# A change to a kernel

A Trainium2 kernel in raw Bass. Each change is traced through the code before it is run; then its result is given, and at the end why.

## The inputs

From the reference program:

~~~python
D_MODEL = 1024
BATCH = 1
SEQ = 256
DEPTH = 1
CHUNK = 64
Q_BLOCK = 128
POOL_WINDOWS = (2, 4, 8, 16)
N_POOL_GROUPS = len(POOL_WINDOWS)
POOL_WIDTH = D_MODEL // 2
POOL_GROUP = POOL_WIDTH // N_POOL_GROUPS
N_HEADS = 4
HEAD_DIM = D_MODEL // 16
V_HEAD_DIM = 2 * HEAD_DIM
QK_WIDTH = N_HEADS * 2 * HEAD_DIM
ATTN_WIDTH = N_HEADS * V_HEAD_DIM
ROT_DIM = HEAD_DIM // 4
ROPE_THETA = 500000.0
N_BRANCHES = 2
IN_WIDTH = POOL_WIDTH + 2 * QK_WIDTH + ATTN_WIDTH + N_BRANCHES * D_MODEL
N_EXPERTS = 32
TOP_K = 4
D_EXPERT = D_MODEL
SWIGLU_LIMIT = 7.0
SWIGLU_ALPHA = 1.702
NORM_EPS = 1e-6
kernel_name = "hybrid_pool_diffattn_moe_block"
_drawn_inputs = setup_inputs
def setup_inputs(seed: int = 0) -> dict:
    key = jax.random.key(seed)
    ks = jax.random.split(key, 26)
    f32 = jnp.float32
    nrm = lambda k, shape, sc: jax.random.normal(k, shape, f32) * sc
    L, D, E, F = DEPTH, D_MODEL, N_EXPERTS, D_EXPERT
    return {
        "x": nrm(ks[0], (BATCH, SEQ, D), 1.0),
        "mix_norm_g": 1.0 + nrm(ks[1], (L, D), 0.05),
        "w_in": nrm(ks[2], (L, D, IN_WIDTH), D ** -0.5),
        "b_branch_gate": nrm(ks[3], (L, N_BRANCHES * D), 0.02),
        "pool_w": nrm(ks[4], (L, N_POOL_GROUPS, POOL_GROUP, POOL_GROUP), POOL_GROUP ** -0.5),
        "pool_scale": 1.0 + nrm(ks[5], (L, POOL_WIDTH), 0.1),
        "pool_up": nrm(ks[6], (L, POOL_WIDTH, D), POOL_WIDTH ** -0.5),
        "q_norm_g": 1.0 + nrm(ks[7], (L, HEAD_DIM), 0.05),
        "k_norm_g": 1.0 + nrm(ks[8], (L, HEAD_DIM), 0.05),
        "lambda_q1": nrm(ks[9], (L, HEAD_DIM), 0.1),
        "lambda_k1": nrm(ks[10], (L, HEAD_DIM), 0.1),
        "lambda_q2": nrm(ks[11], (L, HEAD_DIM), 0.1),
        "lambda_k2": nrm(ks[12], (L, HEAD_DIM), 0.1),
        "subln_g": 1.0 + nrm(ks[13], (L, V_HEAD_DIM), 0.05),
        "attn_up": nrm(ks[14], (L, ATTN_WIDTH, D), ATTN_WIDTH ** -0.5),
        "w_out": nrm(ks[15], (L, D, D), D ** -0.5),
        "ffn_norm_g": 1.0 + nrm(ks[16], (L, D), 0.05),
        "router_w": nrm(ks[17], (L, D, E), D ** -0.5),
        "router_b": nrm(ks[18], (L, E), 0.01),
        "exp_w_gate": nrm(ks[19], (L, E, D, F), D ** -0.5),
        "exp_b_gate": nrm(ks[20], (L, E, F), 0.02),
        "exp_w_up": nrm(ks[21], (L, E, D, F), D ** -0.5),
        "exp_b_up": nrm(ks[22], (L, E, F), 0.02),
        "exp_w_down": nrm(ks[23], (L, E, F, D), F ** -0.5),
        "exp_b_down": nrm(ks[24], (L, E, D), 0.02),
    }
def setup_inputs(seed=0):
    import zlib
    import numpy as np
    out = dict(_drawn_inputs(seed))
    spreads = {}
    factors = {'b_branch_gate': 3.16,
     'lambda_k1': 5.419,
     'exp_b_gate': 7.054,
     'exp_b_up': 8.0,
     'exp_b_down': 6.691}
    for name, (base, spread) in spreads.items():
        noise = np.random.default_rng([zlib.crc32(name.encode()), seed]).standard_normal(out[name].shape)
        drawn = base * np.exp(spread * noise) if base else spread * noise
        out[name] = __import__('jax').numpy.asarray(drawn.astype(out[name].dtype))
    for name, factor in factors.items():
        out[name] = (out[name] * factor).astype(out[name].dtype)
    return out
~~~

## The kernel

This version passes the check below. Parts that the changes do not touch are left out, as marked.

~~~python
from contextlib import ExitStack
import numpy as np
import concourse.bass as bass
from concourse import mybir
ALU = mybir.AluOpType
ACT = mybir.ActivationFunctionType
AX = mybir.AxisListType
F32 = mybir.dt.float32
F32R = mybir.dt.float32r
BF16 = mybir.dt.bfloat16
I32 = mybir.dt.int32
P = 128
D = 1024
S = 256
NT = S // P
NC = D // P
# ... lines 17 to 23 left out
E = 32
TOPK = 4
# ... lines 26 to 28 left out
LAM_INIT = 0.8 - 0.6
MASKED = -1e30
NEVER = 3e38
HALF = 512
SLOTS = 8
PIECE = NC * HALF
# ... lines 35 to 41 stand in the diff
HOLD = 2 * PIECE
ARENA = HOLD + 10896
C_IDENT, C_TRI, C_ONES, C_IOTA, C_INV, C_COS, C_SIN, C_MINUS, C_WIDTH = 0, 128, 256, 384, 448, 512, 528, 544, 545
R_MIXG, R_BGATE, R_PSCALE, R_SUBLN, R_FFNG, R_ROWS = 0, 32, 48, 52, 53, 61
def shape_constants():
    c = np.zeros((P, C_WIDTH), np.float32)
# ... lines 48 to 55 left out
    ang = np.arange(S, dtype=np.float32)[:, None] * inv[None, :]
# ... lines 57 to 60 left out
def build(nc, A, consts, out):
    with ExitStack() as ctx:
        def sb(name, shape, dt=F32):
            return ctx.enter_context(nc.sbuf_tensor(name, shape, dt))
        def sem(name):
            return ctx.enter_context(nc.semaphore(name))
        ps = ctx.enter_context(nc.psum_tensor("ps", [P, 8, HALF], F32))
# ... lines 68 to 73 left out
        small = sb("small", [P, 256])
# ... lines 75 to 77 left out
        ident = con[:, C_IDENT:C_IDENT + P]
# ... lines 79 to 121 left out
        xt = part(NT * D).rearrange("p (t d) -> p t d", t=NT)
        qk_tok = xt.rearrange("p t (w c) -> p w t c", w=2)
        rw = part(NC * E).rearrange("p (c e) -> p c e", c=NC)
        rb = part(E)
        four_rows = part(E)
        part_logit = part(S)
# ... lines 128 to 132 left out
        m_split = pair(places["gate"], places["gate"] + NC * S, NC)
# ... lines 134 to 142 left out
        junk2 = h_in_flat
        assert taken[0] == places["q"]
        x2T = part(NC * S).rearrange("p (c s) -> p c s", c=NC)
        taken[0] = places["q"]
        h_got = part(HALF)
        act_flat = part(HALF)
        actT = part(NC * BLOCK).rearrange("p (c h s) -> p c h s", c=4, h=2)
        y_e = part(HALF)
        left, expo, logit, combf, ranks = [act_flat[:, NT * E * i:NT * E * (i + 1)].rearrange("p (t e) -> p t e", t=NT)
                                           for i in range(5)]
        act_out = act_flat
# ... lines 154 to 162 left out
        next_e = rounded(places["expert"], P).rearrange("p (h s) -> p h s", h=2)
# ... lines 164 to 174 left out
        top = sb("top", [P, NT, 8])
        four = sb("four", [P, NT, 8])
# ... lines 177 to 182 left out
        ss = small[:, 0:2]
        rstd = small[:, 2:4]
        qss = small[:, 8:40].rearrange("p (i g) -> p i g", i=4)
        qrs = small[:, 40:72].rearrange("p (i g) -> p i g", i=4)
        lam2 = small[:, 136:138]
        neglam = small[:, 138:139]
        mx = small[:, 140:144].rearrange("p (b m) -> p b m", b=2)
        den = small[:, 200:216].rearrange("p (u m) -> p u m", m=2)
        rden = small[:, 216:224]
        ratio = small[:, 224:232]
        oeps = small[:, 232:240]
        phalf = small[:, 240:244]
        var = small[:, 244:246]
        qeps = small[:, 246:248]
        oss = small[:, 152:160]
        ors = small[:, 160:168]
        hgate = small[:, 168:184]
        subln8 = small[:, 184:185]
# ... lines 201 to 206 stand in the diff
                  + [(lamv[:, i, :], A[n][0:1, :].broadcast_to([P, HD]))
                     for i, n in enumerate(("lambda_q1", "lambda_q2", "lambda_k1", "lambda_k2"))]
                  + [(poolw, A["pool_w"][0].rearrange("g c d -> c g d")),
                     (rw, A["router_w"][0].rearrange("(c p) e -> p c e", p=P)),
                     (rb, A["router_b"][0:1, :].broadcast_to([P, E]))])
        rows = [(R_MIXG, A["mix_norm_g"].rearrange("l (c p) -> (l c) p", p=P)),
# ... lines 213 to 279 left out
        wo_done = sem("wo_done")
        x2_ready = sem("x2_ready")
        x2_sq = sem("x2_sq")
        x2_var = sem("x2_var")
        x2_std = sem("x2_std")
        x2_root = sem("x2_root")
# ... lines 286 to 291 stand in the diff
        x2T_even = sem("x2T_even")
        x2T_odd = sem("x2T_odd")
        x2T_last = sem("x2T_last")
        part_done = sem("part_done")
        part_moved = sem("part_moved")
        counts_ready = sem("counts_ready")
        four_ready = sem("four_ready")
# ... lines 299 to 304 left out
        pick_ready = sem("pick_ready")
# ... lines 306 to 310 left out
        act_ready = sem("act_ready")
# ... lines 312 to 314 left out
        hg_ready = sem("hg_ready")
        h_turned = sem("h_turned")
        act_T = sem("act_T")
# ... lines 318 to 330 left out
        def cut(w, half):
            return w[:, :, HALF * half:HALF * (half + 1)]
        front = ([w_in[:, :, 512 + 512 * i:1024 + 512 * i] for i in range(3)] + [w_in[:, :, 0:512]]
                 + [w_in[:, :, 2048 + 512 * i:2560 + 512 * i] for i in range(2)]
                 + [whole(A["pool_up"][0])]
                 + [w_in[:, :, 3072 + 512 * i:3584 + 512 * i] for i in range(2)]
                 + [whole(A["attn_up"][0])] + [cut(w_out, 0), cut(w_out, 1)])
# ... lines 338 to 345 stand in the diff
            return LAND + SPLIT.index(n) % HIS
        GB1, WO1 = GB_P + 1, WO_P + 1
        ORDER = [GB1 % LAND, H_SLOT, AUP_P % LAND, hi_slot(AUP_P), WO_P % LAND, hi_slot(WO_P), WO1 % LAND, hi_slot(WO1)]
        LEFT_BY = [None, GB1, AUP_P, WO_P, WO1]
        assert sorted(ORDER) == list(range(SLOTS))
        seat = [ORDER.index(k) for k in range(SLOTS)]
# ... lines 352 to 357 left out
        def split_slot(n, wide=False):
            return tuple(as_chunks(ap, wide) for ap in split_piece(n))
        def hold(k):
            if k == 0:
                return hold_front.rearrange("p (h x) -> p h x", h=2)
            return ring[:, 2 * (k - 1):2 * k, :]
        def hold_chunks(k):
            return hold(k).rearrange("p h (c n) -> p h c n", c=4)
        def landings(k):
# ... lines 367 to 376 stand in the diff
            if n < PAIR:
                return divmod(n, MATRICES)
            return ((E - 2, 0), (E - 2, 1), (E - 1, 0), (E - 1, 1), (E - 2, 2), (E - 1, 2))[n - PAIR]
        h_split = tuple(ring_r[seat[H_SLOT]][:, NC * S * i:NC * S * (i + 1)].rearrange("p (c s) -> p c s", c=NC)
                        for i in range(2))
        PARTS = 4
        def lo_count(n, q):
            return PARTS * SPLIT.index(n) + q + 1
# ... lines 385 to 401 left out
        def front_piece_free(eng, n):
# ... lines 403 to 407 left out
            else:
                eng.wait_ge(wo_done, wo_count(1, n - WO_P))
        @block.sync
        def _(sp):
            def load_matrix(r, base, n):
# ... lines 413 to 425 left out
                expert = base + in_pass
                name = ("exp_w_gate", "exp_w_up", "exp_w_down")[m]
                if not halved(n):
                    src = A[name][0].rearrange("e (p r) n -> p e (r n)", p=P)[:, bass.ds(expert, 1), :]
                    sp.dma_start(hold(k).rearrange("p h x -> p (h x)"),
                                 src.rearrange("p e x -> p (e x)")).then_inc(matrix_in[k], 16)
                    return
                by_half = "e (h p c) n -> p e h c n" if m == 2 else "e (p h c) n -> p e h c n"
                src = A[name][0].rearrange(by_half, p=P, h=2)[:, bass.ds(expert, 1)].rearrange("p e h c n -> p h (e c n)")
                sp.dma_start(hold(k)[:, 0, :], src[:, 0, :]).then_inc(matrix_in[k], 16)
                if halved(n) and not at_start:
                    sp.wait_ge(piece_done, of_round + both_halves)
                if n not in TAIL:
                    sp.dma_start(hold(k)[:, 1, :], src[:, 1, :]).then_inc(lower_in[k], 16)
                    return
                for signal, (c0, c1) in zip(tail_before if n == DOWN30 else tail_last, TAIL[n]):
                    sp.dma_start(hold(k)[:, 1, D * c0:D * c1], src[:, 1, D * c0:D * c1]).then_inc(signal, 16)
# ... lines 443 to 450 left out
            sp.dma_start(xt[:, 0, :], A["x"][0, 0:P, :]).then_inc(x_in[0], 16)
            r0, src = rows[0]
            sp.dma_start(prow[r0:r0 + src.shape[0], :], src).then_inc(mix_in, 16)
            sp.dma_start(xt[:, 1, :], A["x"][0, P:S, :]).then_inc(x_in[1], 16)
# ... lines 455 to 457 left out
            for n, src in enumerate(front):
# ... lines 459 to 465 left out
                sp.dma_start(front_slot(n, wide=src.shape[1] == 4), src).then_inc(slot_in[n % LAND], 16)
                if n == PUP_P + LAND:
                    for k, name in enumerate(("exp_b_gate", "exp_b_up", "exp_b_down")):
                        for row in range(4):
                            half = row // 2
                            sp.dma_start(bias_raw[E * row:E * (row + 1), k, :],
                                         A[name][0][:, HALF * half:HALF * (half + 1)]).then_inc(bias_in, 16)
                if n == GB_P + 1:
                    sp.wait_ge(qk_T, 4)
                    for t in range(NT):
                        sp.dma_start(xt[:, t, :], A["x"][0, P * t:P * (t + 1), :]).then_inc(x_again, 16)
# ... lines 477 to 495 left out
        def _(pe):
            mm, tr = nc.tensor.matmul, nc.tensor.transpose
            ALL = slice(None)
            def piece_wait(n):
                pe.wait_ge(slot_in[n % LAND], 16 * (n // LAND + 1))
            def split_wait(n, q):
                pe.wait_ge(w_hi, PARTS * SPLIT.index(n) + q + 1)
                pe.wait_ge(w_lo, lo_count(n, q))
            def mm3(dst, a, b, start, stop):
                mm(dst, a[0], b[1], start=start, stop=False)
                mm(dst, a[1], b[0], start=False, stop=False)
                return mm(dst, a[0], b[0], start=False, stop=stop)
            def both(ops, *at):
                return tuple(ap[at] for ap in ops)
# ... lines 510 to 518 left out
            tr(ps[:, 6, 0:NC], prow[0:NC, :], ident[0:NC, 0:NC]).then_inc(cols_T, 1)
# ... lines 520 to 526 left out
            def spread_norm():
                pe.wait_ge(rows_in, 16 * 4)
                tr(ps[:, 1, R_BGATE:R_ROWS], prow[R_BGATE:R_ROWS, :],
                   ident[R_BGATE:R_ROWS, R_BGATE:R_ROWS]).then_inc(cols_T, 1)
# ... lines 531 to 571 left out
            def by_channel(s, piece, cc):
                strip_start(s)
                columns = slice(P * cc, P * (cc + 1))
# ... lines 575 to 657 left out
            for t in range(NT):
                pe.wait_ge(o_normed, t + 1)
                for h in range(HEADS):
                    last = tr(ps[:, 2 + t, P * h:P * (h + 1)], otok[:, t, VD * h:VD * (h + 1)], ident)
# ... lines 662 to 667 left out
            def early_logits():
                pe.wait_ge(rw_ready, 1)
                pe.wait_ge(x2T_even, 2)
                for c in range(4):
                    last = mm(ps[E * c:E * (c + 1), 4, 0:S], rw[:, c, :], x2T[:, c, :], start=True, stop=True)
                last.then_inc(part_done, 1)
            def project(t, half):
                for m in range(NC):
                    if t == 0 and half == 0:
                        pe.wait_ge(m_hi, m + 1)
# ... lines 678 to 699 stand in the diff
                    mm(ps[:, bank, :], bias_rows[:, 0, 0:P], bias_rows[:, 1, :], start=True, stop=True)
            def start_from_residual(t, half):
                mm(ps[:, 2 * t + half, :], ident, xt[:, t, HALF * half:HALF * (half + 1)], start=True, stop=True)
            project(0, 0)
            project(1, 0)
# ... lines 705 to 723 stand in the diff
            mm(ps[:, 5, 0:E], tri, chosen[:, 0, :], start=True, stop=True)
            mm(ps[:, 5, E:2 * E], ones, chosen[:, 0, :], start=True, stop=False)
            mm(ps[:, 5, E:2 * E], tri, chosen[:, 1, :], start=False, stop=True).then_inc(rank_done, 1)
# ... lines 727 to 733 stand in the diff
                    for half in range(2):
                        last = mm(ps[BLOCK * half:BLOCK * (half + 1), 6, :], pick[:, t, :],
                                  h2[:, t, HALF * half:HALF * (half + 1)], start=(t == 0), stop=(t == NT - 1))
                last.then_inc(gathered, 1)
            def turn(bank, src):
                for c in range(4):
                    last = tr(ps[:, bank, P * c:P * (c + 1)], src[:, P * c:P * (c + 1)], ident)
                return last
            def scatter(y, weights, signal=None):
                for t in range(NT):
                    for half in range(2):
                        rows = slice(BLOCK * half, BLOCK * (half + 1))
                        last = mm(ps[:, 2 * t + half, :], weights[rows, P * t:P * (t + 1)], y[rows, :],
# ... lines 747 to 755 stand in the diff
                    elif halved(n) and n not in TAIL:
                        pe.wait_ge(lower_in[at], r * (16 * lowers(at, MATRICES * E)) + step * (16 * lowers(at, PASS))
                                   + 16 * lowers(at, n + 1))
                    for c in range(4):
                        if half == 1 and n in TAIL:
                            for landed, (c0, _c1) in zip(tail_before if n == DOWN30 else tail_last, TAIL[n]):
                                if c == c0:
                                    pe.wait_ge(landed, r * 16 + 16)
                        for to in range(2):
                            last = mm(ps[BLOCK * to:BLOCK * (to + 1), bank, :], src[:, c, half, :],
                                      hold_chunks(at)[:, half, c, HALF * to:HALF * (to + 1)],
                                      start=False, stop=(half == 1 and c == 3), skip_group_check=True)
                    last.then_inc(piece_done, 1)
            def biases(k, bank, named):
                mm(ps[:, bank, :], named.rearrange("p h s -> p (h s)"), bias_rows[:, k, :],
                   start=True, stop=False, skip_group_check=True)
            def turn_weights(bank):
                for t in range(NT):
                    last = tr(ps[:, bank, P * t:P * (t + 1)], pickw[:, t].rearrange("p h s -> p (h s)"), ident)
                last.then_inc(pick_T, 1)
            def gate_and_up(r, step, n, i):
# ... lines 777 to 782 left out
                biases(1, 5, next_e)
                product(r, step, n + 1, 5, h_in)
            def turns(i):
                pe.wait_ge(pick_ready, i + 2)
                gather()
                pe.wait_ge(act_ready, i + 1)
                turn(7, act_out).then_inc(act_T, 1)
                turn_weights(5)
                pe.wait_ge(hg_ready, i + 2)
                turn(6, h_got).then_inc(h_turned, 1)
            def expert(r, step, j):
                i = r * E + step * UNROLL + j
                gate_and_up(r, step, MATRICES * j, i)
                turns(i)
                pe.wait_ge(actT_ready, i + 1)
                biases(2, 7, this_e)
# ... lines 799 to 818 stand in the diff
                pe.wait_ge(actT_ready, i + 2)
                product(r, 0, DOWN31, 4, last_actT)
            def experts(r):
# ... lines 822 to 835 stand in the diff
            with pe.If(rounds > 1):
                with pe.Fori(1, rounds) as r:
                    pe.wait_ge(pickT_ready, r * E + 1)
                    pe.wait_ge(y_ready, r * E + 1)
                    scatter(last_y, last_pickT)
                    pe.wait_ge(pick_ready, r * E + 1)
                    gather()
                    pe.wait_ge(hg_ready, r * E + 1)
                    turn(6, h_got).then_inc(h_turned, 1)
# ... lines 845 to 849 left out
        def _(act):
            fn = nc.scalar.activation
            act.dma_start(con[:], consts).then_inc(con_in, 16)
            for r0, src in rows[1:]:
                act.dma_start(prow[r0:r0 + src.shape[0], :], src).then_inc(rows_in, 16)
# ... lines 855 to 857 left out
            for t in range(NT):
                act.wait_ge(x_in[t], 16)
                fn(junk[:, t, :], xt[:, t, :], ACT.Square, accum_out=ss[:, t:t + 1]).then_inc(x_sq, 1)
                act.wait_ge(x_var, t + 1)
                fn(rstd[:, t:t + 1], var[:, t:t + 1], ACT.Sqrt).then_inc(x_std, 1)
            def hi_part(n, q):
# ... lines 864 to 869 left out
                nc.scalar.copy(quarter(hi, q), quarter(ring[:, seat[n % LAND], :], q)).then_inc(w_hi, 1)
# ... lines 871 to 873 left out
            for t in range(NT):
                for q in range(2):
                    act.wait_ge(normed_T, 2 * t + q + 1)
                    place = (slice(None), slice(4 * q, 4 * q + 4), slice(P * t, P * (t + 1)))
                    nc.scalar.copy(h_split[0][place], h_normed[place]).then_inc(h_hi, 1)
            hi_parts(K_P)
            for i in range(4):
# ... lines 881 to 892 left out
                fn(qrs[:, i, :], qrs[:, i, :], ACT.Sqrt).then_inc(qk_std, 1)
# ... lines 894 to 901 left out
            fn(lam2, lam2, ACT.Exp).then_inc(lam_exp, 1)
# ... lines 903 to 929 left out
            def head_squares(t):
# ... lines 931 to 933 left out
                fn(junk[:, t, 0:HALF], ps[:, 3, :], ACT.Square).then_inc(o_ready, 1)
            for step in range(STEPS_ATT):
                b = step % 2
                if step < len(units):
# ... lines 938 to 940 left out
                    for m in range(2):
                        fn(prob[:, b, m, 0:keys], ps[:, 4 + 2 * b + m, 0:keys], ACT.Exp, bias=mx[:, b, m:m + 1],
                           accum_out=den[:, step, m:m + 1]).then_inc(exp_ready, 1)
# ... lines 944 to 946 left out
                if 1 <= step <= len(units):
                    t, h = units[step - 1]
                    act.wait_ge(diff_T, step)
                    nc.scalar.copy(diffT[:, (step - 1) % 2, 0:P * (t + 1)], ps[:, 2, 0:P * (t + 1)]).then_inc(diffT_ready, 1)
# ... lines 951 to 957 left out
            fn(ors, ors, ACT.Sqrt).then_inc(o_std, 1)
# ... lines 959 to 962 left out
            for t in range(NT):
                act.wait_ge(o_T, t + 1)
                fn(o_split[0][:, :, P * t:P * (t + 1)], ps[:, 2 + t, :].rearrange("p (h s) -> p h s", h=HEADS), ACT.Copy,
                   scale=subln8).then_inc(o_hi, 1)
            hi_parts(WO_P)
            for c in range(NC + 4, 2 * NC):
                gate_tanh(c)
            hi_parts(WO_P + 1)
            for m in range(NC):
                act.wait_ge(merged, m + 1)
                nc.scalar.copy(m_split[0][:, m, :], gate[:, NC + m, :]).then_inc(m_hi, 1)
            act.wait_ge(bias_in, 16 * 12)
            nc.scalar.copy(bias_first, bias_raw).then_inc(bias_hi, 1)
            def squares2(t, half):
                act.wait_ge(x2_ready, wo_count(t, half))
                if wo_count(t, half) > 1:
                    act.wait_ge(x2_sq, wo_count(t, half) - 1)
# ... lines 980 to 986 stand in the diff
                for half in range(2):
# ... lines 988 to 1002 stand in the diff
            normed(0)
            act.wait_ge(top_ready, 1)
            for t in range(NT):
                fn(expo[:, t, :], logit[:, t, :], ACT.Exp, bias=negtop[:, t:t + 1]).then_inc(top_exp, 1)
            act.wait_ge(gathered, 1)
            nc.scalar.copy(h_got, ps[:, 6, :]).then_inc(hg_ready, 1)
            act.wait_ge(rounds_ready, 1)
            rounds = act.value_load(rounds_i[0:1, 0:1], min_val=1, max_val=ROUNDS)
            def expert(r, step, j):
                base = step * UNROLL
                done = r * E + base
                act.wait_ge(g_ready, done + (j + 1))
                fn(sig, g1, ACT.Sigmoid, scale=ALPHA).then_inc(sig_ready, 1)
                act.wait_ge(gathered, done + (j + 2))
                nc.scalar.copy(h_got, ps[:, 6, :]).then_inc(hg_ready, 1)
                act.wait_ge(act_T, done + (j + 1))
                nc.scalar.copy(actT.rearrange("p c h s -> p (c h s)"), ps[:, 7, :]).then_inc(actT_ready, 1)
                act.wait_ge(pick_T, done + (j + 1))
                nc.scalar.copy(pickT, ps[:, 5, 0:S]).then_inc(pickT_ready, 1)
                act.wait_ge(piece_done, done * PIECES_PER_EXPERT + (PIECES_PER_EXPERT * j + 6))
                nc.scalar.copy(y_e, ps[:, 7, :]).then_inc(y_ready, 1)
            def last_pair(r):
# ... lines 1025 to 1027 left out
                fn(sig, g1, ACT.Sigmoid, scale=ALPHA).then_inc(sig_ready, 1)
                act.wait_ge(gathered, i + 2)
                nc.scalar.copy(h_got, ps[:, 6, :]).then_inc(hg_ready, 1)
                act.wait_ge(act_T, i + 1)
                nc.scalar.copy(actT.rearrange("p c h s -> p (c h s)"), ps[:, 7, :]).then_inc(actT_ready, 1)
                act.wait_ge(pick_T, i + 1)
                nc.scalar.copy(pickT, ps[:, 5, 0:S]).then_inc(pickT_ready, 1)
                act.wait_ge(g_ready, i + 2)
                fn(sig, g1, ACT.Sigmoid, scale=ALPHA).then_inc(sig_ready, 1)
                act.wait_ge(act_T, i + 2)
                nc.scalar.copy(last_actT.rearrange("p c h s -> p (c h s)"), ps[:, 6, :]).then_inc(actT_ready, 1)
                act.wait_ge(pick_T, i + 2)
                nc.scalar.copy(last_pickT, ps[:, 5, 0:S]).then_inc(pickT_ready, 1)
                act.wait_ge(piece_done, pieces + 2 * (DOWN30 + 1))
                nc.scalar.copy(y_e, ps[:, 7, :]).then_inc(y_ready, 1)
                act.wait_ge(piece_done, pieces + 2 * (DOWN31 + 1))
                nc.scalar.copy(last_y, ps[:, 4, :]).then_inc(y_ready, 1)
            def experts(r):
# ... lines 1046 to 1051 stand in the diff
                with act.Fori(1, rounds) as r:
                    act.wait_ge(gathered, r * E + 1)
                    nc.scalar.copy(h_got, ps[:, 6, :]).then_inc(hg_ready, 1)
                    experts(r)
            for t in range(NT):
                act.wait_ge(scattered, 2 * t + 1)
                nc.scalar.copy(y_out[:, t, 0:HALF], ps[:, 2 * t, :]).then_inc(act_out_ready, 1)
            act.wait_ge(act_out_ready, NT)
            act.dma_start(out[0, P:S, 0:HALF], y_out[:, 1, 0:HALF]).then_inc(out_done, 16)
        @block.gpsimd
        def _(pool):
            steps = [0]
            def own(ins):
                steps[0] += 1
                ins.then_inc(pool_step, 1)
                pool.wait_ge(pool_step, steps[0])
            gp = nc.gpsimd
            own(gp.memset(uT[:, :, 0:PAD], 0.0))
# ... lines 1070 to 1073 left out
            gp.memset(four[:], NEVER).then_inc(four_ready, 1)
            pool.wait_ge(four_ready, 1)
# ... lines 1076 to 1094 left out
            pool.wait_ge(logit_done, 1)
# ... lines 1096 to 1099 left out
        def _(dve):
            v = nc.vector
            steps = [0]
            def own(ins):
                steps[0] += 1
                ins.then_inc(dve_step, 1)
                dve.wait_ge(dve_step, steps[0])
# ... lines 1107 to 1113 left out
            for t in range(NT):
                dve.wait_ge(x_sq, t + 1)
                v.tensor_scalar(var[:, t:t + 1], ss[:, t:t + 1], 1.0 / D, EPS, ALU.mult, ALU.add).then_inc(x_var, 1)
# ... lines 1117 to 1124 left out
            for t in range(NT):
                v.tensor_scalar(diag[:, t, :], ident, rstd[:, t:t + 1], None, ALU.mult).then_inc(diag_ready, 1)
# ... lines 1127 to 1143 left out
            def lo_part(n, q):
                dve.wait_ge(w_hi, PARTS * SPLIT.index(n) + q + 1)
# ... lines 1146 to 1159 left out
            v.tensor_reduce(lam2, lamv[:, 0:2, :], AX.X, ALU.add).then_inc(lam_sum, 1)
            for i in range(4):
# ... lines 1162 to 1166 left out
                if w == 0:
                    v.scalar_tensor_tensor(out=qrs[:, i, :], in0=qss[:, i, :], scalar=1.0 / HD,
                                           in1=qeps[:, t:t + 1].broadcast_to([P, 8]), op0=ALU.mult,
                                           op1=ALU.add).then_inc(qk_var, 1)
                else:
                    v.tensor_scalar(qrs[:, i, :], qss[:, i, :], 1.0 / HD, EPS, ALU.mult, ALU.add).then_inc(qk_var, 1)
# ... lines 1173 to 1184 left out
                v.tensor_tensor(z[:, :, 8:16], z[:, :, 8:16], ropeb[:, :, 8:16], ALU.add).then_inc(qk_ready, 1)
# ... lines 1186 to 1201 left out
            for step in range(len(units)):
# ... lines 1203 to 1211 left out
                v.scalar_tensor_tensor(out=diff[:, b, 0:keys], in0=prob[:, b, 1, 0:keys], scalar=ratio[:, step:step + 1],
                                       in1=prob[:, b, 0, 0:keys], op0=ALU.mult, op1=ALU.add).then_inc(diff_ready, 1)
# ... lines 1214 to 1228 left out
            v.scalar_tensor_tensor(out=ors, in0=oss, scalar=1.0 / VD, in1=oeps, op0=ALU.mult, op1=ALU.add).then_inc(o_var, 1)
# ... lines 1230 to 1256 left out
            for m in range(NC):
# ... lines 1258 to 1263 left out
                v.tensor_tensor(gate[:, NC + m, :], gate[:, m, :], gate[:, NC + m, :], ALU.add).then_inc(merged, 1)
            lo_parts(WO_P + 1)
            dve.wait_ge(bias_hi, 1)
            v.scalar_tensor_tensor(out=bias_rows, in0=bias_first.bitcast(F32), scalar=con[:, C_MINUS:C_MINUS + 1],
                                   in1=bias_raw, op0=ALU.mult, op1=ALU.add).then_inc(bias_ready, 1)
# ... lines 1269 to 1273 left out
            def residual(t, half):
                dve.wait_ge(wo_done, wo_count(t, half))
                z = xt[:, t, HALF * half:HALF * (half + 1)]
                v.tensor_tensor(z, z, ps[:, 4 + 2 * t + half, :], ALU.add).then_inc(x2_ready, 1)
            def first_half(t):
                dve.wait_ge(x2_sq, wo_count(t, 0))
                v.tensor_scalar(ss[:, t:t + 1], ss2[:, t, 0:1], 1.0 / D, EPS, ALU.mult, ALU.add).then_inc(x2_var, 1)
                dve.wait_ge(x2_T, t + 1)
                v.tensor_copy(x2T[:, 0:4, P * t:P * (t + 1)],
                              ps[:, 2 * t, :].rearrange("p (c s) -> p c s", c=4)).then_inc(x2T_even, 1)
            def root_of(t):
                dve.wait_ge(x2_std, t + 1)
                v.reciprocal(rstd[:, t:t + 1], rstd[:, t:t + 1]).then_inc(x2_root, 1)
                dve.wait_ge(x2_root, t + 1)
            def normed(t):
                for half in range(2):
                    v.tensor_scalar(h2[:, t, HALF * half:HALF * (half + 1)].rearrange("q (c p) -> q p c", c=4),
                                    xt[:, t, :].rearrange("q (p h c) -> q p h c", h=2, c=4)[:, :, half, :],
                                    rstd[:, t:t + 1], None, ALU.mult).then_inc(h2_ready, 1)
            residual(0, 0)
            residual(1, 0)
# ... lines 1295 to 1318 stand in the diff
            dve.wait_ge(rank_done, 1)
            own(v.tensor_tensor(ranks, ps[:, 5, 0:2 * E].rearrange("p (t e) -> p t e", t=NT), chosen[:], ALU.mult))
            def rank_block(r):
                return v.tensor_scalar(rank_tab[:, :, E * r:E * (r + 1)], ranks, -1.0 - BLOCK * r, None, ALU.add)
            own(rank_block(0))
# ... lines 1324 to 1334 left out
            name_expert(next_e, 0).then_inc(pick_ready, 1)
# ... lines 1336 to 1343 left out
            v.scalar_tensor_tensor(out=rounds_i[:], in0=cnt, scalar=3.0 * BLOCK, in1=cnt2[:, 1:2],
                                   op0=ALU.is_gt, op1=ALU.add).then_inc(rounds_ready, 1)
# ... lines 1346 to 1357 left out
            dve.wait_ge(h_turned, 1)
# ... lines 1359 to 1361 left out
            def expert(r, step, j):
                base = step * UNROLL
                done = r * E + base
                dve.wait_ge(piece_done, done * PIECES_PER_EXPERT + (PIECES_PER_EXPERT * j + 2))
                v.tensor_scalar(g1, ps[:, 4, :], LIMIT, None, ALU.min).then_inc(g_ready, 1)
                weigh(done + j)
                name_expert(this_e, base + j)
                select(done + (j + 1)).then_inc(pick_ready, 1)
                dve.wait_ge(sig_ready, done + (j + 1))
                v.tensor_tensor(gs, g1, sig, ALU.mult).then_inc(expert_step, 1)
                dve.wait_ge(piece_done, done * PIECES_PER_EXPERT + (PIECES_PER_EXPERT * j + 4))
                swiglu(done * 2 + (2 * j + 2))
                name_expert(next_e, base + (j + 1))
                dve.wait_ge(h_turned, done + (j + 2))
                gathered_in()
            def swiglu(steps_done):
                v.tensor_scalar(u1, ps[:, 5, :], LIMIT, -LIMIT, ALU.min, ALU.max).then_inc(expert_step, 1)
                dve.wait_ge(expert_step, steps_done)
                v.scalar_tensor_tensor(out=act_out.rearrange("q (c p) -> q p c", c=4),
                                       in0=u1.rearrange("q (p c) -> q p c", c=4), scalar=1.0,
                                       in1=gs.rearrange("q (p c) -> q p c", c=4), op0=ALU.add,
                                       op1=ALU.mult).then_inc(act_ready, 1)
            def last_pair(r):
# ... lines 1385 to 1390 left out
                select(i + 1).then_inc(pick_ready, 1)
# ... lines 1392 to 1395 left out
                name_expert(next_e, E - 1)
                dve.wait_ge(h_turned, i + 2)
# ... lines 1398 to 1402 left out
                v.tensor_tensor(gs, g1, sig, ALU.mult).then_inc(expert_step, 1)
                dve.wait_ge(piece_done, pieces + 2 * (UP31 + 1))
                swiglu(i * 2 + 4)
                dve.wait_ge(piece_done, pieces + 2 * (DOWN31 + 1))
            def experts(r):
# ... lines 1408 to 1413 stand in the diff
                with dve.Fori(1, rounds) as r:
                    v.memset(y_e, 0.0)
                    select(r * E).then_inc(pick_ready, 1)
                    name_expert(next_e, 0)
                    dve.wait_ge(h_turned, r * E + 1)
                    gathered_in()
                    experts(r)
            for t in range(NT):
                dve.wait_ge(scattered, 2 * t + 2)
                v.tensor_copy(y_out[:, t, HALF:D], ps[:, 2 * t + 1, :]).then_inc(dve_out_ready, 1)
# ... lines 1424 to 1441 left out
~~~

## The check

Each version is built for the chip and then run in the instruction-level simulator with its race detector on. The run must end, and the outputs must be finite and agree with the reference within bounds. A version can fail by a data race, a semaphore race, a deadlock, NaN or inf, wrong values, a read of memory that it has not written, or a refusal by the build. The simulator fills memory that was never written with NaN and refuses most reads of bytes that still belong to an earlier tile.

## Change 1, to the kernel above

~~~diff
--- before.py
+++ after.py
@@ -35,7 +35,7 @@
 BLOCK = 64
 ROUNDS = S // BLOCK
 UNROLL = 5
-STEPS = E // UNROLL
+STEPS = E // UNROLL - 1
 PIECES_PER_EXPERT = 6
 MATRICES = 3
 HOLDS = 5
@@ -201,6 +201,7 @@
         esum = small[:, 188:190]
         negtop = small[:, 190:192]
         ss2 = small[:, 196:200].rearrange("p (t h) -> p t h", t=NT)
+        last_ss = small[:, 250:251]
         cnt = small[0:1, 192:193]
         cnt2 = small[0:1, 194:196]
         params = ([(gq, A["q_norm_g"][0:1, :].broadcast_to([P, HD])), (gk, A["k_norm_g"][0:1, :].broadcast_to([P, HD]))]
@@ -286,6 +287,7 @@
         h2_ready = sem("h2_ready")
         x2_T = sem("x2_T")
         logit_done = sem("logit_done")
+        logit_first = sem("logit_first")
         top_ready = sem("top_ready")
         top_exp = sem("top_exp")
         rw_ready = sem("rw_ready")
@@ -338,8 +340,10 @@
         Q_P, K_P, V_P, U_P, GA_P, PUP_P, GB_P, AUP_P, WO_P = 0, 1, 2, 3, 4, 6, 7, 9, 10
         FRONT = len(front)
         WO_ORDER = [(0, 0), (1, 0), (0, 1), (1, 1)]
+        QUARTER = HALF // 2
+        LAST_A, LAST_B = len(WO_ORDER), len(WO_ORDER) + 1
         def wo_count(t, half):
-            return WO_ORDER.index((t, half)) + 1
+            return LAST_B if (t, half) == WO_ORDER[-1] else WO_ORDER.index((t, half)) + 1
         LAND, HIS, H_SLOT = 4, 3, 7
         SPLIT = [K_P, V_P, U_P, GA_P, GA_P + 1, PUP_P, GB_P, GB_P + 1, AUP_P, WO_P, WO_P + 1]
         def hi_slot(n):
@@ -367,10 +371,11 @@
             return MATRICES * E // HOLDS + (1 if k < MATRICES * E % HOLDS else 0)
         PASS = MATRICES * UNROLL
         PAIR = MATRICES * (E - 2)
+        FINE = E - 5
         GATE30, UP30, GATE31, UP31, DOWN30, DOWN31 = range(PAIR, PAIR + 6)
         TAIL = {DOWN30: ((0, 2), (2, 4)), DOWN31: ((0, 2), (2, 3), (3, 4))}
         def halved(n):
-            return matrix(n)[1] == 2 or n < PAIR and n % PASS == 6
+            return matrix(n)[1] == 2 or n % PASS == 6 or n >= MATRICES * FINE
         def lowers(k, end):
             return len([n for n in range(k, end, HOLDS) if halved(n) and n not in TAIL])
         def matrix(n):
@@ -678,22 +683,39 @@
                         pe.wait_ge(m_lo, m + 1)
                     if t == 0 and m % 2 == 0:
                         split_wait(WO_P + half, m // 2)
-                    if t == 1 and half == 1 and m == 5:
-                        early_logits()
                     last = mm3(ps[:, 4 + 2 * t + half, :], both(m_split, ALL, m, slice(P * t, P * (t + 1))),
                                both(split_slot(WO_P + half), ALL, m), start=(m == 0), stop=(m == NC - 1))
                 last.then_inc(wo_done, 1)
+            def project_last(part, between):
+                columns = slice(QUARTER * part, QUARTER * (part + 1))
+                for m in range(NC):
+                    if m in between:
+                        between[m]()
+                    last = mm3(ps[:, 7, columns], both(m_split, ALL, m, slice(P, S)),
+                               both(split_slot(WO_P + 1), ALL, m, columns), start=(m == 0), stop=(m == NC - 1))
+                last.then_inc(wo_done, 1)
+            def turn_last(part):
+                pe.wait_ge(x2_ready, (LAST_A, LAST_B)[part])
+                for c in (2 * part, 2 * part + 1):
+                    last = tr(ps[:, 3, P * c:P * (c + 1)], xt[:, 1, P * (4 + c):P * (5 + c)], ident)
+                last.then_inc(x2_T, 1)
             def turn_half(t, q):
                 pe.wait_ge(x2_ready, wo_count(t, q))
                 for c in range(4):
                     last = tr(ps[:, 2 * t + q, P * c:P * (c + 1)],
                               xt[:, t, P * (4 * q + c):P * (4 * q + c + 1)], ident)
                 last.then_inc(x2_T, 1)
-            def token_logits(t, q):
-                for c in range(4 * q, 4 * q + 4):
+            def token_logits(t, chunks):
+                for c in chunks:
                     last = mm(ps[:, 5 + t, 0:E], x2T[:, c, P * t:P * (t + 1)], rw[:, c, :],
                               start=False, stop=(c == NC - 1))
                 return last
+            def logits_of_first_tile():
+                pe.wait_ge(part_moved, 1)
+                for t in range(NT):
+                    mm(ps[:, 5 + t, 0:E], part_logit[:, P * t:P * (t + 1)], four_rows, start=True, stop=False)
+                pe.wait_ge(x2T_odd, 1)
+                token_logits(0, range(4, 8)).then_inc(logit_first, 1)
             def keep_clock(n, bank):
                 pe.wait_ge(bias_ready, 1)
                 for _ in range(n):
@@ -705,19 +727,16 @@
             turn_half(0, 0)
             project(0, 1)
             turn_half(1, 0)
-            project(1, 1)
-            turn_half(0, 1)
-            pe.wait_ge(part_moved, 1)
-            for t in range(NT):
-                mm(ps[:, 5 + t, 0:E], part_logit[:, P * t:P * (t + 1)], four_rows, start=True, stop=False)
-            turn_half(1, 1)
-            pe.wait_ge(x2T_odd, 1)
-            token_logits(0, 1)
+            project_last(0, {4: lambda: turn_half(0, 1), 7: early_logits})
+            project_last(1, {3: logits_of_first_tile, 6: lambda: turn_last(0)})
+            pe.wait_ge(x2T_last, 1)
+            token_logits(1, range(4, 6))
+            turn_last(1)
+            keep_clock(2, 4)
+            pe.wait_ge(x2T_last, 2)
+            token_logits(1, range(6, 8)).then_inc(logit_done, 1)
+            start_from_residual(0, 0)
             keep_clock(1, 4)
-            pe.wait_ge(x2T_last, 1)
-            token_logits(1, 1).then_inc(logit_done, 1)
-            start_from_residual(0, 0)
-            start_from_residual(0, 1)
             pe.wait_ge(counts_ready, 1)
             pe.wait_ge(chosen_ready, 1)
             tri, ones = counts[:, 0, :], counts[:, 1, :]
@@ -727,7 +746,7 @@
             for t in range(NT):
                 last = mm(ps[0:1, 7, 0:E], ones[:, 0:1], chosen[:, t, :], start=(t == 0), stop=(t == NT - 1))
             last.then_inc(rank_done, 1)
-            start_from_residual(1, 0)
+            start_from_residual(0, 1)
             keep_clock(1, 4)
             def gather():
                 for t in range(NT):
@@ -747,9 +766,11 @@
                                   start=False, stop=True, skip_group_check=True)
                         if signal:
                             last.then_inc(signal, 1)
-            def product(r, step, n, bank, src):
+            def product(r, step, n, bank, src, between=None):
                 at = n % HOLDS
                 for half in range(2):
+                    if half == 1 and between:
+                        between()
                     if half == 0:
                         pe.wait_ge(matrix_in[at], r * (16 * landings(at)) + step * (16 * PASS // HOLDS)
                                    + 16 * (n // HOLDS + 1))
@@ -799,20 +820,27 @@
                 product(r, step, MATRICES * j + 2, 7, actT)
             def last_pair(r):
                 i = r * E + E - 2
+                def turn_last_rows():
+                    pe.wait_ge(act_ready, i + 2)
+                    turn(6, act_out).then_inc(act_T, 1)
+                    turn_weights(5)
                 gate_and_up(r, 0, GATE30, i)
-                turns(i)
+                pe.wait_ge(pick_ready, i + 2)
+                gather()
+                pe.wait_ge(act_ready, i + 1)
+                turn(7, act_out).then_inc(act_T, 1)
+                pe.wait_ge(hg_ready, i + 2)
+                turn(6, h_got).then_inc(h_turned, 1)
+                turn_weights(5)
+                biases(0, 4, next_e)
                 pe.wait_ge(h_in_ready, i + 2)
-                biases(0, 4, next_e)
                 product(r, 0, GATE31, 4, h_in)
                 pe.wait_ge(pickT_ready, i + 2)
                 biases(1, 5, next_e)
                 product(r, 0, UP31, 5, h_in)
                 pe.wait_ge(actT_ready, i + 1)
                 biases(2, 7, this_e)
-                pe.wait_ge(act_ready, i + 2)
-                turn(6, act_out).then_inc(act_T, 1)
-                turn_weights(5)
-                product(r, 0, DOWN30, 7, actT)
+                product(r, 0, DOWN30, 7, actT, turn_last_rows)
                 biases(2, 4, next_e)
                 pe.wait_ge(y_ready, i + 2)
                 scatter(y_e, pickT)
@@ -822,14 +850,17 @@
                 with pe.Fori(0, STEPS) as step:
                     for j in range(UNROLL):
                         expert(r, step, j)
+                for j in range(UNROLL * STEPS, E - 2):
+                    expert(r, 0, j)
                 last_pair(r)
             pe.wait_ge(first_pick, 1)
             pe.wait_ge(h2_ready, 2 * NT)
             gather()
-            start_from_residual(1, 1)
+            start_from_residual(1, 0)
             pe.wait_ge(pick_ready, 1)
             pe.wait_ge(hg_ready, 1)
             turn(6, h_got).then_inc(h_turned, 1)
+            start_from_residual(1, 1)
             pe.wait_ge(rounds_ready, 1)
             rounds = pe.value_load(rounds_i[0:1, 0:1], min_val=1, max_val=ROUNDS)
             experts(0)
@@ -980,7 +1011,7 @@
                 fn(junk2, xt[:, t, HALF * half:HALF * (half + 1)], ACT.Square,
                    accum_out=ss2[:, t, half:half + 1]).then_inc(x2_sq, 1)
             def root2(t):
-                act.wait_ge(x2_var, t + 1)
+                act.wait_ge(x2_var, 2 * t + 1)
                 act.wait_ge(x2_sq, wo_count(t, 1))
                 fn(rstd[:, t:t + 1], ss2[:, t, 1:2], ACT.Sqrt, scale=1.0 / D, bias=ss[:, t:t + 1]).then_inc(x2_std, 1)
             def normed(t):
@@ -988,15 +1019,21 @@
                     fn(h2[:, t, HALF * half:HALF * (half + 1)].rearrange("q (c p) -> q p c", c=4),
                        xt[:, t, :].rearrange("q (p h c) -> q p h c", h=2, c=4)[:, :, half, :], ACT.Copy,
                        scale=rstd[:, t:t + 1]).then_inc(h2_ready, 1)
+            def squares_last(part, into):
+                act.wait_ge(x2_ready, (LAST_A, LAST_B)[part])
+                act.wait_ge(x2_sq, (LAST_A, LAST_B)[part] - 1)
+                fn(junk2[:, 0:QUARTER], xt[:, 1, HALF + QUARTER * part:HALF + QUARTER * (part + 1)], ACT.Square,
+                   accum_out=into).then_inc(x2_sq, 1)
             squares2(0, 0)
             squares2(1, 0)
             squares2(0, 1)
             root2(0)
+            act.wait_ge(x2_T, 3)
+            nc.scalar.copy(x2T[:, 4:8, 0:P], ps[:, 1, :].rearrange("p (c s) -> p c s", c=4)).then_inc(x2T_odd, 1)
             act.wait_ge(part_done, 1)
             nc.scalar.copy(part_logit, ps[:, 4, 0:S]).then_inc(part_moved, 1)
-            act.wait_ge(x2_T, 3)
-            nc.scalar.copy(x2T[:, 4:8, 0:P], ps[:, 1, :].rearrange("p (c s) -> p c s", c=4)).then_inc(x2T_odd, 1)
-            squares2(1, 1)
+            squares_last(0, last_ss)
+            squares_last(1, ss2[:, 1, 1:2])
             root2(1)
             act.wait_ge(wo_done, wo_count(1, 1))
             act.wait_ge(x2_root, 1)
@@ -1046,6 +1083,8 @@
                 with act.Fori(0, STEPS) as step:
                     for j in range(UNROLL):
                         expert(r, step, j)
+                for j in range(UNROLL * STEPS, E - 2):
+                    expert(r, 0, j)
                 last_pair(r)
             experts(0)
             with act.If(rounds > 1):
@@ -1295,24 +1334,35 @@
             first_half(0)
             residual(0, 1)
             first_half(1)
+            def residual_last(part):
+                dve.wait_ge(wo_done, (LAST_A, LAST_B)[part])
+                z = xt[:, 1, HALF + QUARTER * part:HALF + QUARTER * (part + 1)]
+                v.tensor_tensor(z, z, ps[:, 7, QUARTER * part:QUARTER * (part + 1)], ALU.add).then_inc(x2_ready, 1)
+            def last_turned(part):
+                dve.wait_ge(x2_T, (LAST_A, LAST_B)[part])
+                v.tensor_copy(x2T[:, 4 + 2 * part:6 + 2 * part, P:S],
+                              ps[:, 3, QUARTER * part:QUARTER * (part + 1)].rearrange("p (c s) -> p c s", c=2)
+                              ).then_inc(x2T_last, 1)
+            def mark_chosen(t):
+                own(v.scalar_tensor_tensor(out=logit[:, t, :], in0=ps[:, 5 + t, 0:E],
+                                           scalar=rstd[:, t:t + 1], in1=rb, op0=ALU.mult, op1=ALU.add))
+                own(v.max(top[:, t, :], logit[:, t, :]))
+                own(v.tensor_copy(four[:, t, 0:TOPK], top[:, t, 0:TOPK]))
+                own(v.match_replace(left[:, t, :], four[:, t, :], logit[:, t, :], NEVER))
             root_of(0)
-            residual(1, 1)
-            dve.wait_ge(x2_T, 4)
-            v.tensor_copy(x2T[:, 4:8, P:S], ps[:, 3, :].rearrange("p (c s) -> p c s", c=4)).then_inc(x2T_last, 1)
+            residual_last(0)
+            dve.wait_ge(four_ready, 1)
+            dve.wait_ge(logit_first, 1)
+            mark_chosen(0)
+            last_turned(0)
+            dve.wait_ge(x2_sq, LAST_A)
+            v.scalar_tensor_tensor(out=ss[:, 1:2], in0=last_ss, scalar=1.0 / D, in1=ss[:, 1:2], op0=ALU.mult,
+                                   op1=ALU.add).then_inc(x2_var, 1)
+            residual_last(1)
+            last_turned(1)
             root_of(1)
             dve.wait_ge(logit_done, 1)
-            for t in range(NT):
-                last = v.scalar_tensor_tensor(out=logit[:, t, :], in0=ps[:, 5 + t, 0:E],
-                                              scalar=rstd[:, t:t + 1], in1=rb, op0=ALU.mult, op1=ALU.add)
-            own(last)
-            for t in range(NT):
-                last = v.max(top[:, t, :], logit[:, t, :])
-            own(last)
-            dve.wait_ge(four_ready, 1)
-            own(v.tensor_copy(four[:, :, 0:TOPK], top[:, :, 0:TOPK]))
-            for t in range(NT):
-                last = v.match_replace(left[:, t, :], four[:, t, :], logit[:, t, :], NEVER)
-            own(last)
+            mark_chosen(1)
             v.tensor_tensor(chosen[:], left, logit, ALU.not_equal).then_inc(chosen_ready, 1)
             v.tensor_scalar(negtop, top[:, :, 0], -1.0, None, ALU.mult).then_inc(top_ready, 1)
             normed(1)
@@ -1408,6 +1458,8 @@
                 with dve.Fori(0, STEPS) as step:
                     for j in range(UNROLL):
                         expert(r, step, j)
+                for j in range(UNROLL * STEPS, E - 2):
+                    expert(r, 0, j)
                 last_pair(r)
             experts(0)
             with dve.If(rounds > 1):
~~~

### Trace

1. Hunks in order.
- STEPS goes from 6 to 5. `last_ss` is column 250 of `small`. New semaphore `logit_first`.
- LAST_A=4, LAST_B=5, and `wo_count(1,1)` goes from 4 to 5. FINE=27, and `halved` changes.
- PE: `project(1,1)` is split into two `project_last` calls in bank 7; `turn_last` in bank 3; `token_logits` in banks 5 and 6.
- PE: `start_from_residual` is re-spaced over banks 0 to 3. `product` gains `between`. `last_pair` is reordered (banks 4 to 7). Static experts 25 to 29 are added.
- ACT: `squares_last`, the `root2` wait, and the copy order.
- DVE: `residual_last`, `last_turned`, `mark_chosen`. The static experts are added on ACT and DVE too.

2. Expert counts. The loop covers 5*5=25 experts, `range(25, 30)` covers five, and the pair covers 30 and 31. For j=25 with step=0, ACT has `done = r * E`, so it waits for `g_ready` r*32+26, the value that step 5, j=0 used to give. The matrix number is n=75, and `n // HOLDS + 1` is 16, against 5*3+1=16 in the old form. These agree. The SP loading loop is left out, so its use of STEPS cannot be checked here.

3. `halved`. Inside the loop n is 0 to 14: m==2, or n%15==6. From n>=81 every matrix is halved, and those lie in static code where `lowers(at, n + 1)` counts directly. The dropped `n < PAIR` matters only at n=96, which does not exist. `lowers(at, PASS)` is unchanged, because 81 lies past the 75 loop matrices.

4. Counts in the second-norm stage. `x2_ready` goes 1 (0,0), 2 (1,0), 3 (0,1), 4 and 5 from `residual_last`. `x2_T` goes 1, 2, 3 from `turn_half`, then 4 and 5 from `turn_last`, which matches `(LAST_A, LAST_B)[part]`. `x2_sq` reaches 5 after `squares_last(1)`, and `root2(1)` waits for `wo_count(1,1)`=5. `x2_var` is 1 and 2 from `first_half`, then 3; `root2(1)` waits for 2*1+1=3. Values line up.

5. Could this stage deadlock? At m=4 of part 0, `turn_half(0, 1)` needs `x2_ready` 3, which needs `wo_done` 3. `early_logits` needs `x2T_even` 2 from `first_half(1)`. At m=3 of part 1, PE needs `part_moved` and `x2T_odd`; ACT gives these after `x2_T` 3 and `part_done`, both already issued by PE. At m=6, `turn_last(0)` needs `x2_ready` 4, from `residual_last(0)`, which needs `wo_done` 4 from part 0. DVE stands before `mark_chosen(0)` then, so no cycle appears.

6. Bank 7 during the split. Part 0 ends with `last.then_inc(wo_done, 1)`, taking `wo_done` to 4. DVE then passes `dve.wait_ge(wo_done, (LAST_A, LAST_B)[part])` and reads `ps[:, 7, QUARTER * part:...]`, columns 0 to 255 on all 128 partitions. PE meanwhile issues `project_last(1, ...)`, whose m=0 matmuls write `ps[:, 7, 256:512]`, the same bank and the same four quadrants. Does a wait hold PE back? For m=0 to 2 there is no entry in `between`; at m=3 the waits concern `part_moved` and `x2T_odd`, neither of which follows the DVE read. The first wait on that read is `turn_last(0)` at m=6, through `x2_ready` 4. So matmuls of m=0 to 5 are unordered with the DVE read of bank 7. The Trainium skill's page "PSUM — Partial Sum Buffer" says a TensorE write and a VectorE access to one bank and quadrant collide even at disjoint columns. Before the change the bank was written once by `project(1, 1)` and read only after its end. This is a PSUM bank conflict. `start=True` of part 1 clears only bits, so finished sums of part 0 are not altered by it.

7. Bank 3. `turn_last(1)` writes columns 256 to 511 after `x2_ready` 5. DVE issues `residual_last(1)` after `last_turned(0)`, and PE has also passed `pe.wait_ge(x2T_last, 1)` before it. That read is therefore finished first.

8. Banks 5 and 6. `mark_chosen(0)` reads bank 5 after `logit_first`; later PE logits go to bank 6. The next bank 5 write is the rank matmul, behind `chosen_ready`. Closed.

9. `start_from_residual(1, 1)` writes bank 3 after `x2T_last` 2; bank 2 was read by `first_half(1)`, whose `x2T_even` 2 PE waited for in `early_logits`. `keep_clock(2, 4)` writes bank 4 after ACT's copy, since `part_moved` was awaited. Ordered.

10. `ss[:, 1:2]` is read and rewritten by DVE. Its producer in `first_half(1)` is followed by the `own` waits of `mark_chosen(0)`, so it has landed. Column 250 of `small` meets no printed view; views in left-out lines are not visible.

11. `last_pair` on PE. `biases(0, 4, next_e)` used to follow `pe.wait_ge(h_in_ready, i + 2)`; now it precedes it. Who writes `next_e`? DVE: `name_expert(next_e, E - 1)`, after `select(i + 1).then_inc(pick_ready, 1)` and just before `dve.wait_ge(h_turned, i + 2)`. PE has waited for `pick_ready` i+2, `act_ready` i+1 and `hg_ready` i+2. `pick_ready` comes earlier in DVE order. Lines 1392 to 1395 are left out, but `expert` places the renaming directly after `swiglu`, which increments `act_ready`, and UP30 itself still needs the old `next_e`. `hg_ready` is ACT's and depends on `gathered`. The printed call carries no increment, so the printed waits do not order the write before PE's read. The old wait closed this through `gathered_in`. This is a second race, on SBUF.

12. Rest of `last_pair`. `turn_weights(5)` follows `act_ready` i+1, when DVE has read bank 5. `turn_last_rows` writes bank 6 in the middle of DOWN30; its input is awaited with `act_ready` i+2, which depends on UP31, issued earlier. No hang there.

13. Ranking. The bank 7 conflict comes first in time and follows from fully printed lines: DVE's read is released exactly as PE goes on writing that bank. The unordered read of `next_e` comes later and is of the same class. Counts and deadlock checks hold. The forecast is a data race, met first on PSUM bank 7.

Verdict before the run: it fails with a data race (chance of passing: 6 in 100).

### Result

The version failed with a data race.

~~~text
PsumBankConflict: PSUM bank conflict (core 0): DVE READ(ps) and the earlier PE WRITE(ps) both use PSUM bank 7, partitions 0-31, and nothing orders them: the earlier instruction is PE instruction #1017 and engine DVE is only synchronized with PE instructions through #1008.
Prior Instruction I-2003 :  PE Matmult out=[dt.float32@ps_set+3840:[[4096, 128], [1, 256]]] in=[dt.float32r@ring_r7_set+1280:[[4096, 128], [1, 256]], dt.float32r@arena_r_set+12928:[[19088, 128], [1, 128]]] start_tensor_calc=False stop_tensor_calc=False tile_size=(128, 128) tile_position=(0, 0) 
Current Instruction I-5351 : DVE TensorTensor wait:S[wo_done]>=4 out=[dt.float32@arena_set+17920:[[19088, 128], [1, 256]]] in=[dt.float32@arena_set+17920:[[19088, 128], [1, 256]], dt.float32@ps_set+3584:[[4096, 128], [1, 256]]] op=AluOpType.add  update:S[x2_ready]++1
~~~

## Trying a fix

Step 6 found it: PE #1017 writes `ps_set+3840`, bank 7 column 256, beside DVE's read at `ps_set+3584`, synchronized only through #1008. Bank 2 is free once `early_logits` passes `x2T_even` 2, so part 1 keeps its overlap there. Step 11's `next_e` race needs `h_in_ready` first.

~~~diff
--- before.py
+++ after.py
@@ -692,5 +692,5 @@
                     if m in between:
                         between[m]()
-                    last = mm3(ps[:, 7, columns], both(m_split, ALL, m, slice(P, S)),
+                    last = mm3(ps[:, (7, 2)[part], columns], both(m_split, ALL, m, slice(P, S)),
                                both(split_slot(WO_P + 1), ALL, m, columns), start=(m == 0), stop=(m == NC - 1))
                 last.then_inc(wo_done, 1)
@@ -833,6 +833,6 @@
                 turn(6, h_got).then_inc(h_turned, 1)
                 turn_weights(5)
+                pe.wait_ge(h_in_ready, i + 2)
                 biases(0, 4, next_e)
-                pe.wait_ge(h_in_ready, i + 2)
                 product(r, 0, GATE31, 4, h_in)
                 pe.wait_ge(pickT_ready, i + 2)
@@ -1338,5 +1338,6 @@
                 dve.wait_ge(wo_done, (LAST_A, LAST_B)[part])
                 z = xt[:, 1, HALF + QUARTER * part:HALF + QUARTER * (part + 1)]
-                v.tensor_tensor(z, z, ps[:, 7, QUARTER * part:QUARTER * (part + 1)], ALU.add).then_inc(x2_ready, 1)
+                v.tensor_tensor(z, z, ps[:, (7, 2)[part], QUARTER * part:QUARTER * (part + 1)],
+                                ALU.add).then_inc(x2_ready, 1)
             def last_turned(part):
                 dve.wait_ge(x2_T, (LAST_A, LAST_B)[part])
~~~

Part 1 now writes bank 2 while DVE reads bank 7. Its own read ends with `x2_ready` 5, which PE awaits in `turn_last(1)` before `start_from_residual(1, 0)` reuses bank 2. The `next_e` write again precedes its reader, and `turn(6, h_got)` is issued before that wait, so no deadlock arises. No count changes. The main risk is in left-out lines: the loading loop with the new `halved`, and column 250 of `small`. Chance of passing: 77 in 100.

The patched version passed the check.

The run confirms that with part 1 in bank 2 and the `h_in_ready` wait first, the check reports nothing more; no chip ran it. The bank patch cures the conflict without a new wait and keeps the overlap. The moved wait gives up only the early issue of `biases(0, 4, next_e)`. Since no run tested that hunk alone, its need rests on the code. Part 0 could move instead, to bank 0, behind a wait on `x2T_even`.

## Why change 1 failed

The passing kernel finished all of `project(1, 1)` before `residual(1, 1)` read bank 7, so `wo_done` released DVE when PE had no more of that projection to write there, and the later writes of bank 7 stand behind further waits. Change 1 raises `wo_done` to 4 after part 0, while the matmuls of part 1 still go to that bank. The message names the bank and the missing order, and its two addresses show disjoint columns. The Trainium skill's page "PSUM — Partial Sum Buffer" gives the rule: two engines that access one bank and quadrant at the same time collide, disjoint columns included. On a chip such a collision raises an error and mostly gives the reader wrong data; no chip ran this version.

The trace in hindsight. The forecast was right, and step 6 decided it. Recounted, these hold: 26 for `g_ready`, 16 for n=75, 81 for the halved start, and the counts of `x2_T`, `x2_sq` and `x2_var`. Step 11's second race, on `next_e`, rests partly on left-out lines and was not reported by the run. The patched version does not have it, because `pe.wait_ge(h_in_ready, i + 2)` again precedes `biases(0, 4, next_e)`. The first result settles the bank doubt only. The unseen loading loop of step 2 is untouched by the repair, and the patched version passed in the simulator.

To carry over. When one accumulation is split into column parts so that a reader can start early, check whether the parts share a PSUM bank. If they do, and no wait holds the later part back until the read is done, the completion count of the first part releases the reader while the matmul engine goes on writing that bank.
